# A change to a kernel

A Trainium2 kernel in Tile. Each change is traced through the code before it is run; then its result is given, and at the end why.

## The inputs

From the reference program:

~~~python
D_MODEL = 2048
BATCH = 1
SEQ = 512
DEPTH = 1
DEC_BATCH = 8
DEC_SEQ = 16
PAST_LEN = 512
CHUNK = 64
HEAD_DIM = 128
GDN_HEADS = 8
GDN_CONV = 4
SWA_HEADS = 8
SWA_KV_HEADS = 2
SWA_GROUP = SWA_HEADS // SWA_KV_HEADS
WINDOW = 128
D_FF = 5632
FFN_CONV = 3
N_MOD = 6
EPS = 1e-6
GDN_WIDTH = GDN_HEADS * HEAD_DIM
SWA_WIDTH = SWA_HEADS * HEAD_DIM
KV_WIDTH = SWA_KV_HEADS * HEAD_DIM
QKV_D_WIDTH = 3 * GDN_WIDTH
MIX_WIDTH = GDN_WIDTH + SWA_WIDTH
IN_WIDTH = QKV_D_WIDTH + GDN_WIDTH + 2 * GDN_HEADS + SWA_WIDTH + 2 * KV_WIDTH
kernel_name = 'hybrid_gdn_swa_convffn_stream_step'
_drawn_inputs = setup_inputs
def setup_inputs(seed: int = 0) -> dict:
    key = jax.random.key(seed)
    kit = iter(jax.random.split(key, 40))
    f32 = jnp.float32
    def nrm(shape, scale=1.0):
        return jax.random.normal(next(kit), shape, f32) * scale
    dt = jnp.exp(jax.random.uniform(next(kit), (DEPTH, GDN_HEADS), f32, math.log(1e-3), math.log(1e-1)))
    return {
        'x_prompt': nrm((BATCH, SEQ, D_MODEL)),
        'x_sample': nrm((DEC_BATCH, DEC_SEQ, D_MODEL)),
        'state_conv_qkv': nrm((DEPTH, DEC_BATCH, GDN_CONV - 1, QKV_D_WIDTH)),
        'state_delta': nrm((DEPTH, DEC_BATCH, GDN_HEADS, HEAD_DIM, HEAD_DIM), 0.1),
        'cache_swa_k': nrm((DEPTH, DEC_BATCH, WINDOW, SWA_KV_HEADS, HEAD_DIM)),
        'cache_swa_v': nrm((DEPTH, DEC_BATCH, WINDOW, SWA_KV_HEADS, HEAD_DIM)),
        'state_ffn_conv': nrm((DEPTH, DEC_BATCH, FFN_CONV - 1, 2 * D_FF)),
        'c_prompt': nrm((BATCH, D_MODEL)),
        'c_sample': nrm((DEC_BATCH, D_MODEL)),
        'ada_w': nrm((DEPTH, D_MODEL, N_MOD * D_MODEL), 0.5 * D_MODEL ** -0.5),
        'ada_b': nrm((DEPTH, N_MOD * D_MODEL), 0.1),
        'norm1_w': 1.0 + nrm((DEPTH, D_MODEL), 0.05),
        'norm2_w': 1.0 + nrm((DEPTH, D_MODEL), 0.05),
        'w_in': nrm((DEPTH, D_MODEL, IN_WIDTH), D_MODEL ** -0.5),
        'conv_qkv_w': nrm((DEPTH, GDN_CONV, QKV_D_WIDTH), GDN_CONV ** -0.5),
        'a_log': jnp.log(jax.random.uniform(next(kit), (DEPTH, GDN_HEADS), f32, 1.0, 16.0)),
        'dt_bias': dt + jnp.log(-jnp.expm1(-dt)),
        'gdn_norm_w': 1.0 + nrm((DEPTH, HEAD_DIM), 0.05),
        'q_norm_w': 1.0 + nrm((DEPTH, HEAD_DIM), 0.05),
        'k_norm_w': 1.0 + nrm((DEPTH, HEAD_DIM), 0.05),
        'sinks': nrm((DEPTH, SWA_HEADS), 0.5),
        'w_o': nrm((DEPTH, MIX_WIDTH, D_MODEL), MIX_WIDTH ** -0.5),
        'w_up': nrm((DEPTH, D_MODEL, 2 * D_FF), D_MODEL ** -0.5),
        'ffn_conv_w': nrm((DEPTH, FFN_CONV, 2 * D_FF), FFN_CONV ** -0.5),
        'ffn_conv_b': nrm((DEPTH, 2 * D_FF), 0.02),
        'w_down': nrm((DEPTH, D_FF, D_MODEL), D_FF ** -0.5),
    }
def setup_inputs(seed=0):
    import zlib
    import numpy as np
    out = dict(_drawn_inputs(seed))
    spreads = {}
    factors = {'gdn_norm_w': 7.27, 'q_norm_w': 28.155, 'sinks': 64.0, 'ffn_conv_b': 8.0}
    for name, (base, spread) in spreads.items():
        noise = np.random.default_rng([zlib.crc32(name.encode()), seed]).standard_normal(out[name].shape)
        drawn = base * np.exp(spread * noise) if base else spread * noise
        out[name] = __import__('jax').numpy.asarray(drawn.astype(out[name].dtype))
    for name, factor in factors.items():
        out[name] = (out[name] * factor).astype(out[name].dtype)
    return out
~~~

## The kernel

This version passes the check below. Parts that the changes do not touch are left out, as marked.

~~~python
import numpy as np
import concourse.bass as bass
import concourse.tile as tile
from concourse import mybir
F32 = mybir.dt.float32
F32R = mybir.dt.float32r
I32 = mybir.dt.int32
AF = mybir.ActivationFunctionType
ALU = mybir.AluOpType
AX = mybir.AxisListType
# ... lines 11 to 22 stand in the diff
LEAD1 = 12.0
# ... lines 24 to 35 stand in the diff
KC = 16
NT = 640
HALF = 320
NB = 8
TS = 16
DFF = 5632
NFF = 44
# ... lines 43 to 59 left out
def ps_evac(nc, ps, outp, outd, vp=lambda a: a):
    if isinstance(ps, list):
        for s in range(2):
            nc.scalar.copy(out=outp[:, s], in_=ps[s][:, 0:256])
            nc.scalar.copy(out=outd[:, s], in_=ps[s][:, 256:320].rearrange("p (b t) -> p b t", t=TS))
    else:
        nc.scalar.copy(out=outp, in_=vp(ps[:, :, 0:256]))
        nc.scalar.copy(out=outd, in_=ps[:, :, 256:320].rearrange("p s (b t) -> p s b t", t=TS))
def ps_halves(ps):
    return ps[:, :, 0:256], ps[:, :, 256:320].rearrange("p s (b t) -> p s b t", t=TS)
class Engine:
    def __init__(self, model, eng, key):
        self.model, self.eng, self.key = model, eng, key
    def __getattr__(self, op):
        f = getattr(self.eng, op)
        def call(*args, **kw):
            self.model.account(self.key, op, args, kw)
            return f(*args, **kw)
        return call
class Model:
# ... lines 80 to 87 left out
    def account(self, e, op, args, kw):
        out = args[0] if args else kw["out"]
        ins = [v for k, v in kw.items() if k not in ("out", "accum_out") and hasattr(v, "space")]
        t = max([self.clk[e], self.free.get(out.name, 0.0)] + [self.rdy.get(x.name, 0.0) for x in ins])
# ... lines 92 to 94 left out
        if op == "dma_start":
# ... lines 96 to 105 left out
            for x in ins:
                self.used[x.name] = max(self.used.get(x.name, 0.0), t)
            return
        if e == "pe":
# ... lines 110 to 112 left out
            elif "tile_position" in kw:
                c /= 3.4
        elif e == "act":
            c = 0.06 + n / 1050.0
            f = kw.get("func")
# ... lines 118 to 120 left out
        elif e == "dve":
# ... lines 122 to 125 left out
        for x in (out, kw.get("accum_out")):
            if x is not None:
                self.rdy[x.name] = t + c + 0.2
        for x in ins + [out]:
            self.used[x.name] = max(self.used.get(x.name, 0.0), t + c + 0.2)
    def at(self, need):
        return max([0.0] + [max(self.rdy.get(x.name, 0.0), self.free.get(x.name, 0.0)) for x in need or ()])
    def ok(self, need):
        return self.at(need) <= self.clk["pe"] + SLACK[isinstance(need, tuple)]
# ... lines 135 to 139 left out
    def tile(self, shape, dtype, name, tag=None, bufs=None):
        kw = {k: v for k, v in (("tag", tag), ("bufs", bufs)) if v}
        t = self.pool.tile(shape, dtype, name=name, **kw)
        log = self.log.setdefault(tag or name, [])
        log.append(t.name)
        b = bufs or self.bufs
        if len(log) > b:
            self.m.free[t.name] = self.m.used.get(log[-1 - b], 0.0)
        return t
# ... lines 149 to 156 left out
    def take(self, shape, dtype, name, key=None):
# ... lines 158 to 164 left out
    def tile(self, shape, dtype, tag, name):
        return self.ring.take([P, self.n], dtype, name)[:, 0:shape[1]]
class Lane:
    def __init__(self, model):
        self.m, self.q, self.need = model, [], None
    def add(self, gen):
        self.q.append(gen)
    def step(self, force=False):
        n, t0 = 0, self.m.clk["pe"]
        while self.q and (force or (self.m.ok(self.need) and self.m.room())):
            force = False
            r = next(self.q[0], self)
            n += r is not None
            if r is self:
                self.q.pop(0)
                r = ()
            self.need = r
            if r is None or self.m.clk["pe"] > t0 + TLIM:
                break
        return n
class Kern:
# ... lines 186 to 192 left out
    def rsqrt(self, pool, v, y, shape, tag, eng=None):
# ... lines 194 to 199 left out
        for _ in range(3):
# ... lines 201 to 203 left out
    def run(self):
        tc = self.tc
        E = mybir.EngineType
        with tc.tile_pool(name="cst", bufs=1) as cp, \
             tc.tile_pool(name="act", bufs=1) as ap, \
             tc.tile_pool(name="wgt", bufs=1) as wp, \
             tc.tile_pool(name="psm", bufs=2, space=PSUM) as pm, \
             tc.manual_schedule(engines={E.PE, E.Activation, E.DVE, E.Pool, E.SP}):
            self.cp, self.ap, self.wp, self.pm = (Tiles(self.nc, p, b) for p, b in ((cp, 1), (ap, 1), (wp, 1), (pm, 2)))
            self.rraw, self.rhi, self.rlo = (Ring(self.wp, t, 3) for t in ("raw", "hi", "lo"))
            self.skew, self.rsum = 0, None
            self.consts()
            with tc.tile_pool(name="psx", bufs=2, space=PSUM) as px:
# ... lines 217 to 220 left out
    def consts(self):
# ... lines 222 to 232 left out
        self.A = [cp.tile([P, KC, 9], F32, name=f"A{i}") for i in range(2)]
    def new_acts(self, nm):
        out = []
        for k in range(KC):
            hi = self.ap.tile([P, NT], F32R, tag=f"ah{k}", name=f"{nm}h{k}")
            lo = self.ap.tile([P, NT], F32R, tag=f"al{k}", name=f"{nm}l{k}")
            out.append((hi, lo))
        return out
    def split_act(self, src, hi, lo):
        nc = self.nc
        nc.scalar.copy(out=hi, in_=src)
        nc.vector.tensor_tensor(out=lo, in0=src, in1=hi.bitcast(F32), op=ALU.subtract)
    def add_unit(self, h, *srcs, op=None, pool=False, keep=None):
        self.units.append(([k for k, _ in srcs], h if isinstance(h, tuple) else (h,) * len(srcs), op, pool, keep))
        for k, ap in srcs:
            if k not in self.rleft:
                if ap is not None:
                    self.rorder.append((k, ap))
                self.rleft[k] = 0
            self.rleft[k] += 1
    def add_block(self, key, src):
        for r in range(2):
            for h in range(2):
                self.add_unit(h, ((key, r), src[:, r]))
    def build_stream(self):
# ... lines 258 to 260 left out
        for g in range(4):
            for i in range(3):
                self.add_unit(0, (("e", i, g), d["win"][i, :, g // 2, (g % 2) * 512:(g % 2 + 1) * 512]))
        for i in range(3, 44):
            self.add_block(("in", i), d["win"][i])
        for f in range(KC):
# ... lines 267 to 295 stand in the diff
    def issue_raw(self):
        while self.rpos < len(self.rorder) and not self.rleft.get(self.rraw.peek(), 0):
            k, src = self.rorder[self.rpos]
            self.rpos += 1
            t = self.rraw.take([P, 1024], F32, "raw", k)
            self.nc.sync.dma_start(out=t[:, 0:src.shape[-1]], in_=src)
            self.rtile[k] = t
    def prep_next(self):
        self.issue_raw()
        keys, h, op, pool, keep = self.units[self.apos]
        src = [self.rtile[k] if k[0] == "s" else self.rtile[k][:, i * 512:(i + 1) * 512].rearrange(
            "p (k m) -> p k m", k=4) for k, i in zip(keys, h)]
        if op is not None:
            e = self.nc.gpsimd if pool else self.nc.vector
            t = self.rsum.take([P, 4, P], F32, "wsum")
            e.tensor_tensor(out=t, in0=src[0], in1=src[1], op=op)
            src = [t]
            if keep is not None:
                self.rtile[keep] = t
            self.release(keys)
            keys = ()
        self.ltile[self.apos] = src[0], keys
# ... lines 318 to 324 left out
    def split_next(self):
# ... lines 326 to 328 left out
        hi = self.rhi.take([P, 4, P], F32R, "whi")
        lo = self.rlo.take([P, 4, P], F32R, "wlo")
        src, keys = self.ltile.pop(self.spos)
        nc.scalar.copy(out=hi, in_=src)
        nc.vector.tensor_tensor(out=lo, in0=src, in1=hi.bitcast(F32), op=ALU.subtract)
        self.release(keys)
        self.utile[self.spos] = (hi, lo)
        self.spos += 1
    def next_unit(self):
        while self.spos < min(self.upos + self.UB, len(self.units)):
            self.split_next()
        u = self.utile.pop(self.upos)
        self.upos += 1
        return u
    def mm_quarter(self, ps, unit, acts, first, last, kw={}):
        nc = self.nc
        hi, lo = unit
        for k, (xh, xl) in enumerate(acts):
            for i, (w, x) in enumerate(((hi, xh), (hi, xl), (lo, xh))):
# ... lines 348 to 350 left out
    def mm_unit(self, ps, unit, acts, first, last):
        nc = self.nc
        hi, lo = unit
        n = len(acts)
        for k in range(n):
            xh, xl = acts[k]
            for i, (w, x) in enumerate(((hi, xh), (hi, xl), (lo, xh))):
# ... lines 358 to 362 left out
    def tick(self):
        for ln in self.lanes.values():
            ln.step()
    def pump(self):
        m, lanes = self.nc, self.lanes.values()
        if not sum(ln.step() for ln in lanes):
# ... lines 369 to 372 left out
            if wait:
                ln = min(wait, key=lambda ln: m.at(ln.need))
                m.clk["pe"] = max(m.clk["pe"], m.at(ln.need))
                ln.step(True)
    def wait(self, *need):
        m = self.nc
        while m.at(need) > m.clk["pe"] + 0.3:
            if not sum(ln.step() for ln in self.lanes.values()):
                m.clk["pe"] += 0.3
    def drain(self, *names):
        while any(self.lanes[n].q for n in names):
            self.pump()
    def until(self, key):
        while key not in self.done:
            self.pump()
    def main_ps(self):
        ps = self.pm.tile([P, 2, 512], F32, tag="mm", name="mm")
        return ps, [ps[:, s, 0:HALF] for s in range(2)]
    def block(self, acts):
        ps, pv = self.main_ps()
# ... lines 393 to 456 left out
    def row_rstd(self, pool, acc, rB):
        nc = self.nc
        self.wait(*acc)
# ... lines 460 to 474 left out
        nc.scalar.copy(out=rB[:, 0:512], in_=p1)
# ... lines 476 to 478 left out
    def modulate(self, pool, ts, i, ks):
        nc = self.nc
        def bc(v):
            return v[:, 1:9].rearrange("p (s b) -> p s b", s=2).unsqueeze(3).to_broadcast([P, 2, 4, TS])
        prev = None
        for t, kc in zip(ts, ks):
            A, sh = self.A[i][:, kc], self.modv(3 * i, kc)
# ... lines 486 to 495 left out
    def phase0(self):
        nc, tc, d = self.nc, self.tc, self.d
        with tc.tile_pool(name="p0", bufs=1) as p0, tc.tile_pool(name="ar0", bufs=6) as arp:
# ... lines 499 to 504 left out
            acc = [p0.tile([P, NT], F32, name=f"ss_acc{i}") for i in range(2)]
# ... lines 506 to 513 left out
            for k in range(KC):
                x = xs[k]
                if k < 2:
                    sq = acc[k]
                else:
                    sq = p0.tile([P, NT], F32, tag="sq", name="sq", bufs=2)
# ... lines 520 to 527 left out
            rB = p0.tile([P, NT], F32, name="rB")
# ... lines 529 to 546 left out
            self.drain("w")
# ... lines 548 to 555 left out
        nc.scalar.copy(out=st[:, :, 0:16], in_=rv)
# ... lines 557 to 561 left out
        ps, pv = self.main_ps()
# ... lines 563 to 577 left out
    def ab_post(self, pool, a48, cab):
# ... lines 579 to 588 left out
        def bc(v):
            return v.unsqueeze(1).to_broadcast([P, 5, 8])
# ... lines 591 to 622 left out
        for (lo, n, w, r) in ((0, 32, cab[:, C_UP:C_UP + P], gp), (32, 8, cab[:, C_UD:C_UD + P], g[:, 4, :]),
                              (40, 32, self.ones, gp), (72, 8, cab[:, C_BD:C_BD + P], g[:, 4, :]),
                              (80, 64, self.ones, gm.rearrange("p b h -> p (b h)"))):
# ... lines 626 to 640 left out
        pr = self.bank("psA", "ab_pr")
# ... lines 642 to 649 left out
    def conv_ext(self, n, st):
# ... lines 651 to 653 left out
        ext = self.xp.tile([P, 667], F32, tag="ext", name="ext", bufs=2)
# ... lines 655 to 657 left out
    def conv_block(self, ps, ext, n, so, dst):
# ... lines 659 to 661 left out
        pp, pd = ps_halves(ps)
        nc.scalar.copy(out=ext[:, 3:515].rearrange("p (s c) -> p s c", s=2), in_=pp)
        nc.scalar.copy(out=ed[:, :, 3:19].rearrange("p (s b) t -> p s b t", s=2), in_=pd)
# ... lines 665 to 689 left out
    def base_inverse(self, h, dm, nbr):
        nc, gp, v, g = self.nc, self.gp, self.nc.vector, self.nc.gpsimd
        HB = TS // 2
# ... lines 693 to 709 left out
        pr = gp.tile([40, HB * HB * HB], F32, tag="pr", name="pr", bufs=1)
# ... lines 711 to 724 left out
        sh = [40, HB, HB, HB]
# ... lines 726 to 783 left out
    def gdn_a(self, h, kq, vT):
# ... lines 785 to 793 left out
        def sqsum(ps, out, n):
            sq = gp.tile([P, NT], F32, tag="t25", name="sq", bufs=1)
# ... lines 796 to 815 left out
        pd = bank("pd")
# ... lines 817 to 875 left out
    def finish(self, h, po, n, tl, tag, bank, r, oT):
# ... lines 877 to 879 left out
        sq = gp.tile([P, w], F32, tag="sq" + tag, name="sqf", bufs=1)
# ... lines 881 to 891 left out
        on = gp.tile([P, w], F32, tag="sq" + tag, name="on", bufs=1).rearrange("p (t c) -> p t c", c=P)
# ... lines 893 to 930 left out
        nc.scalar.copy(out=vn, in_=pvn[:, 0:P])
# ... lines 932 to 994 left out
    def swa_norm_k(self, sp, kv, kr, kw):
# ... lines 996 to 999 left out
        sq = sp.tile([P, 5, P], F32, tag="t2", name="ksq", bufs=1)
# ... lines 1001 to 1043 left out
    def swa_rq(self, sp, q):
# ... lines 1045 to 1047 left out
        for g in range(2):
# ... lines 1049 to 1052 left out
            sq = sp.tile([P, 512], F32, tag="t2", name="qsq", bufs=1)
# ... lines 1054 to 1079 left out
    def swa_pair(self, sp, p, q, kw, V):
# ... lines 1081 to 1089 left out
        for c2 in range(4):
            pb = self.bank("psA", "sps")
            yield [kw[kv], pb]
            for c in (2 * c2, 2 * c2 + 1):
                lo = max(0, 128 - 64 * c)
# ... lines 1095 to 1097 left out
            for c in (2 * c2, 2 * c2 + 1):
                lo = max(0, 128 - 64 * c)
# ... lines 1100 to 1105 left out
        for g in range(2):
            pa = self.bank("psA", "pta").rearrange("p (m c) -> p m c", c=P)
            pb = self.bank("psA", "ptb").rearrange("p (m c) -> p m c", c=P)
            yield [s, pa, pb]
            A = sp.tile([P, 4, P], F32, tag="t3", name="pA", bufs=1)
# ... lines 1111 to 1141 left out
    def swa_dec(self, sp, qd, kw, Vn):
# ... lines 1143 to 1162 left out
        for g in range(2):
            pa = self.bank("psA", "dta").rearrange("p (m c) -> p m c", c=P)
            pb = self.bank("psA", "dtb").rearrange("p (m c) -> p m c", c=P)
            yield [s, pa, pb]
            A = sp.tile([P, 4, P], F32, tag="t3", name="dA", bufs=1)
# ... lines 1168 to 1224 left out
    def phase1(self):
# ... lines 1226 to 1230 left out
        with tc.tile_pool(name="c1", bufs=1) as c1, tc.tile_pool(name="kqp", bufs=1) as kp, \
             tc.tile_pool(name="gdx", bufs=1) as xp:
# ... lines 1233 to 1248 left out
            with tc.tile_pool(name="swa", bufs=1, reuse_waits="tile") as sp, \
                 tc.tile_pool(name="ar1", bufs=4, reuse_waits="tile") as arp:
# ... lines 1251 to 1290 left out
                self.drain("a", "c", "w", "e")
            with tc.tile_pool(name="gdn", bufs=1, reuse_waits="tile") as gp:
# ... lines 1293 to 1307 left out
                self.drain("a", "b", "c", "i")
                self.mix_start()
    def zblock(self):
        ps = self.block(self.h)
        z = self.xp.tile([P, NT], F32, tag="ext", name="z", bufs=2)
# ... lines 1313 to 1317 left out
    def late_z(self, h):
        z = self.xp.tile([P, NT], F32, tag="ext", name="z", bufs=2)
# ... lines 1320 to 1332 left out
    def mix_start(self):
        nc = self.nc
        acts, mix, raw, n = self.h, [], {}, [0]
# ... lines 1336 to 1339 left out
        def load():
            if order:
                k = order.pop(0)
# ... lines 1343 to 1347 left out
        def split(k):
            hi = self.ap.tile([P, NT], F32R, tag=f"ah{k}", name=f"mh{k}")
            lo = self.ap.tile([P, NT], F32R, tag=f"al{k}", name=f"ml{k}")
            self.split_act(raw[k], hi, lo)
            mix.append((hi, lo))
            if k not in own:
                load()
        def part(un, k):
            return un[0][:, k:k + 1], un[1][:, k:k + 1]
        ol = {}
        for k in sorted(set(own)):
# ... lines 1359 to 1363 left out
        for _ in range(4):
            load()
        ps, pv = self.main_ps()
        for u in range(4):
            un = self.next_unit()
            for k in range(4):
                kc = 4 * u + k
                self.mm_unit(pv, part(un, k), acts[kc:kc + 1], kc == 0, kc == 15)
                if 2 <= kc < 10:
                    split(kc - 2)
        z = self.xp.tile([P, NT], F32, tag="ext", name="z", bufs=2)
# ... lines 1375 to 1377 left out
        ps, pv = self.main_ps()
        for u in range(4):
            un = self.next_unit()
            for k in range(4):
# ... lines 1382 to 1384 left out
                self.mm_unit(pv, part(un, k), mix[kc:kc + 1], kc == 0, kc == 15)
        self.mix, self.wo0 = mix, ps
    def head(self, h):
# ... lines 1388 to 1395 left out
        def part(i):
            ext = self.conv_ext(3 * h + i, st)
# ... lines 1398 to 1407 left out
            self.conv_block(ps, ext, 3 * h + i, so, dst)
            return i < 2 or vT
        part(0)
        part(1)
        return lambda: (kq, part(2))
    def phase2(self):
        nc, tc, d = self.nc, self.tc, self.d
        v = nc.vector
        self.px = None
# ... lines 1417 to 1423 stand in the diff
            self.pm2, xr, wp2 = Tiles(nc, pm2, 2), Tiles(nc, xr, 1), Tiles(nc, wp2, 1)
            self.rraw.extend(wp2, "rawx", 2)
            self.rhi.extend(wp2, "hix", 1)
            self.rlo.extend(wp2, "lox", 1)
            self.rsum = Ring(wp2, "sum", 3)
            self.skew, self.UB, self.xr, self.nbank = 2, 4, xr, 0
            self.x = xs = []
            def load():
# ... lines 1432 to 1434 left out
                xs.append([xr.tile([P, HALF], F32, tag=f"x{k}_{i}", name=f"xr{k}_{i}") for i in range(2)])
                for i in range(2):
                    nc.gpsimd.dma_start(out=xs[k][i], in_=d["xT"][:, k, i * HALF:(i + 1) * HALF])
            for _ in range(3):
                load()
            with tc.tile_pool(name="opx", bufs=1, reuse_waits="tile") as ox:
                self.ox = Tiles(nc, ox, 1)
                with tc.tile_pool(name="p2a", bufs=1, reuse_waits="tile") as pa:
                    self.attn_out(Tiles(nc, pa, 1), load)
                with tc.tile_pool(name="ffn", bufs=1, reuse_waits="tile") as fp:
                    self.ffn(Tiles(nc, fp, 1))
                with tc.tile_pool(name="dn", bufs=1, reuse_waits="tile") as dp:
                    self.down(Tiles(nc, dp, 1))
    def attn_out(self, pa, load):
        nc, v, xs = self.nc, self.nc.vector, self.x
        acc = [pa.tile([P, HALF], F32, name=f"acc{i}") for i in range(2)]
        sq, rB = [None, None], [pa.tile([P, HALF], F32, name=f"rB{i}") for i in range(2)]
        self.stile = lambda: pa.tile([P, HALF], F32, tag="st", name="st", bufs=4)
        self.arp, self.arn, self.arw, self.asb = Slots(Ring(self.ox, "ex", 8), NT), 8, 512, (pa, "asb")
        self.lanes["w"].add(self.ada(list(range(16, 24)), "", 12))
        def done(f, i, ps):
            x = xs[f][i]
            self.resid(pa, "rst", x, ps, 2, f, i)
            nc.gpsimd.dma_start(out=self.xd[f][:, i * HALF:(i + 1) * HALF], in_=x)
            sq[i] = pa.tile([P, HALF], F32, tag=f"sq{i}", name="sq2") if f else acc[i]
            nc.scalar.activation(out=sq[i], in_=x, func=AF.Square)
            if 0 < f < KC - 1:
                v.tensor_tensor(out=acc[i], in0=acc[i], in1=sq[i], op=ALU.add)
        for f in range(KC - NF):
            load()
            load()
# ... lines 1466 to 1472 stand in the diff
                ps = self.main_ps()[0][:, 0, 0:HALF]
                for u in range(4):
                    un = self.next_unit()
                    self.feed(RATE[0])
                    self.mm_quarter(ps, un, acts[4 * u:4 * u + 4], u == 0, u == 3)
# ... lines 1478 to 1501 stand in the diff
        gm = self.modv(part, f)
        xd = x[:, 256:HALF].rearrange("p (b t) -> p b t", t=TS)
        v.scalar_tensor_tensor(out=x[:, 0:256], in0=ps[:, 0:256], scalar=gm[:, 0:1], in1=x[:, 0:256],
                               op0=ALU.mult, op1=ALU.add)
        t = pool.tile([P, 4, TS], F32, tag=tag, name="rst", bufs=1 + (tag != "t2"))
        v.tensor_tensor(out=t, in0=ps[:, 256:HALF].rearrange("p (b t) -> p b t", t=TS),
                        in1=gm[:, 1 + 4 * s:5 + 4 * s].unsqueeze(2).to_broadcast([P, 4, TS]), op=ALU.mult)
        nc.gpsimd.tensor_tensor(out=xd, in0=xd, in1=t, op=ALU.add)
    def modulated(self, k, s):
        nc, x = self.nc, self.x[k][s]
        def bc(v):
            return v[:, 1 + 4 * s:5 + 4 * s].unsqueeze(2).to_broadcast([P, 4, TS])
# ... lines 1514 to 1547 stand in the diff
            self.ops[p].append((hi, lo))
        self.low[p, j] = low
    def feed(self, n=1.0):
        self.due += n
        while self.bg and self.due >= 1:
            self.due -= 1
            for fn in self.bg.pop(0):
                fn()
        if not self.bg:
            self.due = 0.0
    def pipe(self, ks, ops, s=0, rB=None):
        def mul(k):
            x = self.x[k][s]
            self.nc.vector.tensor_tensor(out=x, in0=x, in1=rB, op=ALU.mult)
        def at(n, seq, fn):
            return [lambda a=a: fn(*a) for a in (seq[n] if 0 <= n < len(seq) else ())]
        one = [[(k,) for k in g] for g in ks]
        return [at(n, one, mul) + at(n - 1, one, lambda k: self.modulated(k, s)) + at(n - 2, ops, self.mixed)
                + at(n - 3, ops, self.operand) + at(n - 4, ops, lambda p, j: self.low.pop((p, j))())
                for n in range(len(ops) + 4)]
    def norm_half(self, pool, s, acc, rB):
        nc, v = self.nc, self.nc.vector
        yield list(acc)
        pq = self.bank("", "rs_q")[0:64, 0:5]
        for t in range(5):
            for i, a in enumerate(acc):
# ... lines 1574 to 1578 left out
        self.rsqrt(pool, m, y, [64, 5], "rs")
        dg = pool.tile([64, 5, 64], F32, tag="rs_d", name="rs_d")
        v.tensor_tensor(out=dg, in0=self.ident[0:64, 0:64].unsqueeze(1).to_broadcast([64, 5, 64]),
                        in1=y.unsqueeze(2).to_broadcast([64, 5, 64]), op=ALU.mult)
        yield [dg]
        p1 = self.bank("", "rs_1")[:, 0:HALF]
        nc.tensor.matmul(out=p1, lhsT=self.ones[0:64, :], rhs=dg.rearrange("p t c -> p (t c)"), start=True, stop=True)
# ... lines 1586 to 1601 stand in the diff
            un = self.next_unit()
            self.feed(self.rate)
            for k in range(4):
                while len(self.ops[p]) <= 4 * h + k:
                    if self.bg:
                        self.feed()
                    else:
                        self.pump()
                x = self.ops[p][4 * h + k]
                self.wait(*x)
                self.mm_quarter(ps, (un[0][:, k:k + 1], un[1][:, k:k + 1]), [x], first and h == 0 and k == 0,
                                h == nh - 1 and k == 3, {} if first else {"skip_group_check": True})
            if h == 0 and step:
                step()
        return ps
    def ffn(self, fp):
        nc, d, v = self.nc, self.d, self.nc.vector
        xs, xr = self.x, self.xr
        cw = fp.tile([P, 88, 4], F32, name="fcw")
# ... lines 1621 to 1623 left out
        def quad(t, s):
            ed = t[:, 514:658].rearrange("p (b t) -> p b t", t=18)
            return t[:, 2 + 256 * s:258 + 256 * s], ed[:, 4 * s:4 * s + 4, 2:18]
        def qin(t):
            return t[:, 0:256], t[:, 256:HALF].rearrange("p (b t) -> p b t", t=TS)
        def add(eng, o, x, y):
            for o, x, y in zip(o, x, y):
                eng.tensor_tensor(out=o, in0=x, in1=y, op=ALU.add)
        def up(i):
            self.pair = i
            p = i % G
            if p == 0:
# ... lines 1636 to 1690 stand in the diff
            st = self.fst[:, 2 * (i % G) + j]
            nc.gpsimd.memset(ext[:, 0:2], 0.0)
            nc.gpsimd.tensor_copy(out=ed[:, :, 0:2], in_=st.rearrange("p (b t) -> p b t", t=2))
            return ext
        def step(slot):
            while self.steps and self.steps[0][0] <= slot:
                self.steps.pop(0)[1]()
        def conv(i, ext):
            p, fso, t = i % G, self.fso, {}
            def head(j):
                c, e = cw[:, 2 * i + j], ext[j]
                t[j] = fp.tile([P, 658], F32, tag="ftm", name="ftm", bufs=2)
# ... lines 1703 to 1710 left out
            def tap(j, k):
                v.scalar_tensor_tensor(out=t[j][:, 0:656], in0=ext[j][:, k:k + 656], scalar=cw[:, 2 * i + j, k:k + 1],
# ... lines 1713 to 1728 left out
            self.steps += sorted(zip(SLOTS2 if i + 1 < NP else SLOTS, fns), key=lambda x: x[0])
        ap = self.ap
        self.acts, raws = {}, {}
        def first_chunks():
# ... lines 1733 to 1736 left out
            for c in range(n):
                hi, lo = (ap.tile([P, NT], F32R, tag=f"a{x}{c}", name=f"m{x}") for x in "hl")
                yield (raws[c],)
                nc.scalar.copy(out=hi, in_=raws[c])
                yield (hi,)
                v.tensor_tensor(out=lo, in0=raws[c], in1=hi.bitcast(F32), op=ALU.subtract)
                self.acts[c] = (hi, lo)
                self.done.add(("m", c))
        for i in range(NFF):
            up(i)
        while self.steps:
            self.steps.pop(0)[1]()
    def fill(self, dp, c0, key):
        nc, v, ox = self.nc, self.nc.vector, self.ox
        self.dops[key] = ops = {p: [] for p in WINO}
        def put(p, t):
            slot, user = self.slots.pop(0)
            while user is not None and user not in self.done:
                yield
            self.slots.append((slot, ("p", key, p)))
            tl = [pool.tile([P, NT if len(slot) == 2 else HALF], F32R, tag=tag, name="dop") for pool, tag in slot]
            yield (t,)
            if len(slot) == 2:
                hi, lo = (x.rearrange("p (k c) -> p k c", k=2) for x in tl)
                nc.scalar.copy(out=hi, in_=t)
                yield (tl[0],)
                v.tensor_tensor(out=lo, in0=t, in1=hi.bitcast(F32), op=ALU.subtract)
                tl = [x[:, i * HALF:(i + 1) * HALF] for x in tl for i in range(2)]
            else:
                for i in range(2):
                    nc.scalar.copy(out=tl[i], in_=t[:, i])
                yield tuple(tl[:2])
                for i in range(2):
                    v.tensor_tensor(out=tl[2 + i], in0=t[:, i], in1=tl[i].bitcast(F32), op=ALU.subtract)
            ops[p] += [(tl[i], tl[2 + i]) for i in range(2)]
        for d in range(2):
            b = {}
            for n, (r, s) in enumerate(((1, 0), (0, 0), (0, 1), (1, 1))):
                b[r, s] = (ox if n < 2 else dp).tile([P, 2, HALF], F32, tag=f"ex{6 + n}", name="mq")
# ... lines 1776 to 1778 left out
            t1, t2, t3, t4 = (dp.tile([P, 2, HALF], F32, tag="stg", name=f"t{n + 1}", bufs=4) for n in range(4))
# ... lines 1780 to 1782 left out
            v.tensor_tensor(out=t1, in0=b[0, 1], in1=b[0, 0], op=ALU.subtract)
            yield from put(5, t1)
            yield (b[1, 1],)
            v.tensor_tensor(out=t3, in0=b[1, 1], in1=b[0, 1], op=ALU.subtract)
            yield (t3,)
            v.tensor_tensor(out=t2, in0=t3, in1=b[0, 0], op=ALU.add)
            yield from put(6, t2)
# ... lines 1790 to 1793 left out
    def down(self, dp):
        nc, v = self.nc, self.nc.vector
        ap, xr, ox = self.ap, self.xr, self.ox
# ... lines 1797 to 1832 left out
        part, x = {}, {}
        for n, pr in self.djobs():
# ... lines 1835 to 1866 left out
    def main_ps2(self, f):
        if f % 2:
            ps = self.pm2.tile([P, 2, 512], F32, tag="mm2", name="mm2")
        else:
            ps = self.pm.tile([P, 2, 512], F32, tag="mm", name="mmd")
        return ps, [ps[:, s, 0:HALF] for s in range(2)]
# ... lines 1873 to 1971 left out
    return tuple(np.ascontiguousarray(t) for t in (yp, ys, pc, pdel, pk, pv, pf, sc, sdel, sk, sv, sf))
# ... lines 1973 to 1984 left out
~~~

## The check

Each version is built for the chip and then run in the instruction-level simulator with its race detector on. The run must end, and the outputs must be finite and agree with the reference within bounds. A version can fail by a data race, a semaphore race, a deadlock, NaN or inf, wrong values, a read of memory that it has not written, or a refusal by the build. The simulator fills memory that was never written with NaN and refuses most reads of bytes that still belong to an earlier tile. Tile gives a tile its slot at its first write; tiles of one tag take their slots in the order in which the code first writes them, while other ready work may be reordered; a deadlock over slots is found when the kernel is built. The race detector takes semaphore waits and drains, with what follows from them, as order. Queue order serves between TensorE's matmuls and transposes, except in the row-tile case below; on another engine it does not order a compute instruction's write after an earlier compute instruction's read, whatever the distance. It also counts as data races, when nothing orders them, two engines on one PSUM bank and 32-partition quadrant, reads included; two matmuls from different row tiles of one tiling mode into one bank and quadrant; and two Pool instructions in which different Q7 cores both read or both write the same 16 partitions, the cores being counted from each operand's start partition. A wait on an engine's compute instruction covers its earlier compute instructions. Most reads of SBUF or PSUM bytes last written under another tensor's name are refused, padding included.

## Change 1, to the kernel above

~~~diff
--- before.py
+++ after.py
@@ -11,12 +11,12 @@
 PSUM = bass.MemoryType.PSUM
 P = 128
 GRP = 4
-ORDER = (2, 4, 5, 1, 6, 7, 3)
+UPORD = (1, 5, 6, 4, 3, 7, 2)
 WINO = (2, 1, 5, 6, 3, 7, 4)
 PLACE = {2: 0, 1: 2, 5: 3, 6: 5, 3: 6, 7: 8, 4: 11}
 ONTO = {6: 1, 7: 1, 4: 1, 3: 5}
 NF = 8
-NP = 5
+NP = 10
 SLACK = (0.0, 0.3)
 TLIM = 1.0
 GAP = 14
@@ -24,12 +24,8 @@
 EZ = (7,)
 ZAT = (3,)
 RATE = (0.4, 1.3, 1.0)
-MIXP = {4: (1, 1), 1: (1, 1), 6: (1, 1), 7: (1, 1), 3: (1, 1)}
-SPOOL = {2: (1, 1), 5: (0, 0), 1: (1, 0), 6: (1, 1), 7: (0, 0)}
-OPER = {5: ((0, 0), (0, 1), ALU.add), 2: ((1, 0), (1, 1), ALU.add), 1: ((0, 0), (1, 1), ALU.add), 3: ((0, 0),),
-        7: ((0, 1), (1, 1), ALU.subtract), 6: ((1, 0), (0, 0), ALU.subtract), 4: ((1, 1),)}
 SLOTS = (1, 3, 2, 4, 4, 6, 7, 8, 10, 10)
-SLOTS2 = (9, 10, 9, 10, 10, 10, 11, 11, 11, 11)
+SLOTS2 = (4, 6, 5, 7, 7, 8, 9, 10, 11, 11)
 DGRP = ((0, 4),) + ((1, 8),) * 5
 DPOOL = {7: 1}
 DM = 2048
@@ -267,29 +263,33 @@
             self.add_block(("o", f), d["wo"][f])
         for f in range(KC - NF, KC):
             self.add_block(("O", f), d["wo"][f])
-        def quarters(tag, i, ps, pool):
-            for p in ps:
+        def product(tag, i, p, h):
+            a = [[((tag, 2 * i + j, r), d["wup"][2 * i + j][:, r]) for r in range(2)] for j in range(2)]
+            self.sum_unit(("s", tag, i, h), a, p, (h, h))
+        for i, p in self.first_jobs():
+            for h in range(2):
+                product("v", i, p, h)
+        for i in range(NFF):
+            for p in UPORD if i >= NP else UPORD[1:6]:
                 for h in range(2):
-                    o = OPER[p]
-                    src = [((tag + "b" * (p == 3 and i < NP), 2 * i + j, r), d["wup"][2 * i + j][:, r]) for j, r in o[:2]]
-                    self.add_unit(h, *src, op=o[2] if len(o) > 2 else None, pool=pool and len(o) > 2 and SPOOL[p][h])
-        for ps in (ORDER[:2], ORDER[2:4]):
-            for i in range(NP):
-                quarters("v" + str(ps[0]), i, ps, True)
-        for i in range(NFF):
-            quarters("u", i, ORDER[4:] if i < NP else ORDER, i < NP)
+                    product("u", i, p, h)
         n = DGRP[0][1]
         for u in range(16 * n // 4):
             self.add_unit(u % 2, (("d", u // 2), d["wdn"][u // 2]))
         for job, p in self.djobs():
             f = 2 * n + 2 * job
-            a = [[(("d", f + j), d["wdn"][f + j], r) for r in range(2)] for j in range(2)]
-            t = {k: (("s", f, k), None, 0) for k in (5, 6)}
-            src, op = {1: ((a[0][0],), None), 5: ((a[1][0], a[1][1]), ALU.add), 6: ((t.get(5), a[0][0]), ALU.subtract),
-                       2: ((a[0][1],), None), 7: ((a[0][0], a[1][0]), ALU.subtract),
-                       3: ((a[0][1], t.get(6)), ALU.subtract), 4: ((a[1][1],), None)}[p]
-            self.add_unit(tuple(x[2] for x in src), *(x[:2] for x in src), op=op, pool=DPOOL.get(p),
-                          keep=t[p][0] if p in t else None)
+            a = [[(("d", f + j), d["wdn"][f + j]) for r in range(2)] for j in range(2)]
+            self.sum_unit(("s", "d", job), a, p, (0, 1), DPOOL.get(p))
+    def sum_unit(self, key, a, p, h, pool=False):
+        t = {k: (key + (k,), None, 0) for k in (5, 6)}
+        a = [[x + (i,) for x, i in zip(row, h)] for row in a]
+        src, op = {1: ((a[0][0],), None), 5: ((a[1][0], a[1][1]), ALU.add), 6: ((t[5], a[0][0]), ALU.subtract),
+                   2: ((a[0][1],), None), 7: ((a[0][0], a[1][0]), ALU.subtract),
+                   3: ((a[0][1], t[6]), ALU.subtract), 4: ((a[1][1],), None)}[p]
+        self.add_unit(tuple(x[2] for x in src), *(x[:2] for x in src), op=op, pool=pool,
+                      keep=t[p][0] if p in t else None)
+    def first_jobs(self):
+        return [x[1:] for x in sorted((2 * i + 3 * (p - 1), i, p) for i in range(NP) for p in (1, 2))]
     def djobs(self):
         todo = sorted((7 * n + PLACE[p], n, p) for n in range(8 * (len(DGRP) - 1)) for p in PLACE)
         return [x[1:] for x in todo]
@@ -1417,7 +1417,7 @@
         self.xd = tc.dram_tile([KC, P, NT], F32, name="xd")
         self.md = self.mdt = tc.dram_tile([NFF, P, NT], F32, name="md")
         self.yd = tc.dram_tile([KC, P, NT], F32, name="yd")
-        self.pd = tc.dram_tile([NP, 4, P, HALF], F32, name="pd")
+        self.pd = tc.dram_tile([NP, 2, P, HALF], F32, name="pd")
         with tc.tile_pool(name="xres", bufs=1, reuse_waits="tile") as xr, \
              tc.tile_pool(name="wgt2", bufs=1, reuse_waits="tile") as wp2, \
              tc.tile_pool(name="psm2", bufs=2, space=PSUM) as pm2:
@@ -1466,7 +1466,7 @@
             ps = self.block(self.mix) if f else self.wo0
             for i in range(2):
                 done(f, i, ps[:, i, 0:HALF])
-        self.ops, self.ex, self.low, self.temp, self.bg, self.due = {p: [] for p in ORDER}, [], {}, {}, [], 0.0
+        self.ops, self.ex, self.low, self.temp, self.bg, self.due = {p: [] for p in UPORD}, [], {}, {}, [], 0.0
         for i in range(2):
             acts = [(h[:, i * HALF:(i + 1) * HALF], l[:, i * HALF:(i + 1) * HALF]) for h, l in self.mix]
             for f in range(KC - NF, KC):
@@ -1478,24 +1478,15 @@
                 done(f, i, ps)
             self.lanes["b"].add(self.norm_half(pa, i, (acc[i], sq[i]), rB[i]))
         self.drain("w")
-        for part in range(2):
-            self.rate = RATE[1 + part]
-            for n in range(NP):
-                t = [pa.tile([P, HALF], F32, tag=f"{x}{part}", name=f"q{x}") for x in ("acc", "sq")]
-                if part:
-                    m2 = pa.tile([P, HALF], F32, tag=("acc0", "sq0")[n % 2], name="qm2")
-                    nc.sync.dma_start(out=m2, in_=self.pd[n, 0])
-                for k in range(2):
-                    ps = self.product(ORDER[2 * part + k])
-                    if k == 0:
-                        nc.scalar.copy(out=t[0], in_=ps)
-                    else:
-                        v.tensor_tensor(out=t[1], in0=ps, in1=t[0], op=(ALU.add, ALU.subtract)[part])
-                        if part:
-                            nc.gpsimd.tensor_tensor(out=t[1], in0=t[1], in1=m2, op=ALU.subtract)
-                    nc.sync.dma_start(out=self.pd[n, 2 * part + k], in_=t[k])
-            if part == 0:
-                self.drain("b")
+        self.rate, banks = RATE[1], {}
+        for k, (n, p) in enumerate(self.first_jobs()):
+            if p == 1:
+                banks[n] = self.next_bank()
+            ps = self.product(p, None, 2, banks[n], p == 1)
+            t = pa.tile([P, HALF], F32, tag=("acc0", "sq0")[k % 2], name="part")
+            nc.scalar.copy(out=t, in_=ps)
+            nc.sync.dma_start(out=self.pd[n, p - 1], in_=t)
+        self.drain("b")
         self.feed(99)
     def resid(self, pool, tag, x, ps, part, f, s):
         nc, v = self.nc, self.nc.vector
@@ -1514,34 +1505,31 @@
         A, sh = self.A[1][:, k], self.modv(3, k)
         nc.scalar.activation(out=x[:, 0:256], in_=x[:, 0:256], func=AF.Identity, bias=sh[:, 0:1], scale=A[:, 0:1])
         xd = x[:, 256:HALF].rearrange("p (b t) -> p b t", t=TS)
-        nc.gpsimd.tensor_tensor(out=xd, in0=xd, in1=bc(A), op=ALU.mult)
-        nc.gpsimd.tensor_tensor(out=xd, in0=xd, in1=bc(sh), op=ALU.add)
+        nc.vector.tensor_tensor(out=xd, in0=xd, in1=bc(A), op=ALU.mult)
+        nc.vector.tensor_tensor(out=xd, in0=xd, in1=bc(sh), op=ALU.add)
     def mixed(self, p, j):
+        v = self.nc.vector
         (b11, b12), (b21, b22) = self.x[j], self.x[j + 8]
-        if p in (2, 5):
-            return
-        a, b, op = {4: (b21, b11, ALU.subtract), 1: (b11, b22, ALU.add), 6: (b11, b12, ALU.add),
-                    7: (b21, b22, ALU.add), 3: (b12, b22, ALU.subtract)}[p]
-        t = self.temp[p, j] = self.stile()
-        e = self.nc.gpsimd if MIXP[p][j % 2] else self.nc.vector
-        e.tensor_tensor(out=t, in0=a, in1=b, op=op)
+        if p == 5:
+            t = self.temp[j] = self.stile()
+            v.tensor_tensor(out=t, in0=b12, in1=b11, op=ALU.subtract)
+        elif p == 6:
+            v.tensor_tensor(out=b12, in0=b22, in1=b12, op=ALU.subtract)
+            v.tensor_tensor(out=b11, in0=b12, in1=b11, op=ALU.add)
+        elif p == 4:
+            v.tensor_tensor(out=b21, in0=b21, in1=b11, op=ALU.subtract)
     def operand(self, p, j):
         nc = self.nc
         (b11, b12), (b21, b22) = self.x[j], self.x[j + 8]
-        if p in (2, 5):
-            src = b11 if p == 2 else b22
+        src = self.temp.pop(j) if p == 5 else {1: b11, 2: b21, 3: b22, 6: b11, 7: b12, 4: b21}[p]
+        if p in (1, 2, 3, 5):
+            c = HALF * (p in (3, 5))
+            hi, lo = (t[:, c:c + HALF] for t in self.mix[j + 8 * (p in (2, 3))])
         else:
-            src = self.temp.pop((p, j))
-        if p in (2, 4, 5, 1):
-            c = HALF * (p in (5, 1))
-            hi, lo = (t[:, c:c + HALF] for t in self.mix[j + 8 * (p in (4, 1))])
-        else:
-            def old(k, s):
-                return self.xr.tile([P, HALF], F32R, tag=f"x{k}_{s}", name=f"op{p}_{j}")
             if p == 6:
                 self.ex.append(self.ox.tile([P, NT], F32R, tag=f"ex{j}", name=f"ex{j}"))
-            lo = old(j + 8 if p == 7 else j, int(p == 3))
-            hi = old(j + 8, 1) if p == 3 else self.ex[j][:, HALF * (p == 7):HALF * (p == 7) + HALF]
+            hi = b22.bitcast(F32R) if p == 4 else self.ex[j][:, HALF * (p == 7):HALF * (p == 7) + HALF]
+            lo = src.bitcast(F32R)
         nc.scalar.copy(out=hi, in_=src)
         def low():
             nc.vector.tensor_tensor(out=lo, in0=src, in1=hi.bitcast(F32), op=ALU.subtract)
@@ -1586,16 +1574,12 @@
         nc.scalar.copy(out=rB, in_=p1)
         r = range(8)
         if s == 0:
-            self.bg += self.pipe([[j, j + 8] for j in r], [[(2, j), (4, j)] for j in r], s, rB)
+            self.bg += self.pipe([[j, j + 8] for j in r], [[(1, j), (2, j)] for j in r], s, rB)
         else:
-            self.bg += self.pipe([[j + 8] for j in r] + [[j] for j in r], [[(p, j)] for p in ORDER[2:] for j in r], s, rB)
+            self.bg += self.pipe([[j + 8] for j in r] + [[j] for j in r], [[(p, j)] for p in (3,) + UPORD[1:4] + (7,) for j in r], s, rB)
     def next_bank(self):
-        n = self.nbank % 4
         self.nbank += 1
-        if n < 2:
-            self.btile = [None, None] if n == 0 else self.btile
-            self.btile[n] = self.main_ps2(n)[0]
-        return self.btile[n % 2][:, n // 2, 0:HALF]
+        return self.main_ps2(self.nbank)[0][:, 0, 0:HALF]
     def product(self, p, step=None, nh=2, ps=None, first=True):
         ps = self.next_bank() if ps is None else ps
         for h in range(nh):
@@ -1636,55 +1620,44 @@
                 self.fst = fp.tile([P, 2 * G, 16], F32, tag="fst", name="fst", bufs=2)
                 nc.gpsimd.dma_start(out=self.fst, in_=d["fst"][:, 2 * i:2 * i + 2 * G])
                 self.fso = fp.tile([P, 2 * G, 18], F32, tag="fso", name="fso", bufs=2)
-            t2, t5 = (fp.tile([P, HALF], F32, tag=n, name=n) for n in ("t2", "t5"))
-            e = hs[i] if i < NP else fp.tile([P, HALF], F32, tag="e", name="e")
-            for q, pr in enumerate(ORDER):
-                if i < NP and q < 4:
+            t2, t5, e = (fp.tile([P, HALF], F32, tag=n, name=n) for n in ("t2", "t5", "e"))
+            short = i < NP
+            if short:
+                nc.gpsimd.dma_start(out=t2, in_=self.pd[i, 0])
+            a, b, c = (self.main_ps2(self.nbank + k)[0] for k in range(3))
+            self.nbank += 3
+            bank = {1: a[:, 0], 6: a[:, 0], 5: b[:, 0], 3: b[:, 0], 2: b[:, 1], 4: c[:, 0], 7: c[:, 0]}
+            u2 = t2 if short else a[:, 0, 0:HALF]
+            ext = []
+            for q, pr in enumerate(UPORD):
+                if short and pr in (1, 2):
                     continue
-                ps = self.product(pr, lambda: mid(2 * q, t5))
-                if pr == 2:
+                ps = self.product(pr, lambda: step(2 * q), 2, bank[pr][:, 0:HALF],
+                                  pr in (1, 5, 4, 2) or short and pr == 6)
+                if pr == 1:
                     nc.scalar.copy(out=t2, in_=ps)
-                elif pr == 4:
-                    p4 = ps
                 elif pr == 5:
                     nc.scalar.copy(out=t5, in_=ps)
-                    nc.gpsimd.tensor_tensor(out=e, in0=t2, in1=t5, op=ALU.add)
-                elif pr == 1:
-                    v.tensor_tensor(out=e, in0=ps, in1=e, op=ALU.subtract)
-                    step(7)
+                elif pr == 6 and short:
+                    v.tensor_tensor(out=t2, in0=ps, in1=t2, op=ALU.add)
+                elif pr == 4:
+                    v.tensor_tensor(out=e, in0=t5, in1=ps, op=ALU.subtract)
+                elif pr == 3:
+                    step(9)
                     ext = [prep(i, n) for n in range(2)]
-                    add(v, quad(ext[1], 0), qin(p4), qin(t2))
-                elif pr == 6:
-                    v.tensor_tensor(out=t2, in0=ps, in1=e, op=ALU.add)
+                    add(v, quad(ext[0], 1), qin(ps), qin(u2))
+                    if short:
+                        for o, x in zip(quad(ext[0], 0), qin(self.pd[i, 1])):
+                            nc.gpsimd.dma_start(out=o, in_=x)
                 elif pr == 7:
-                    v.tensor_tensor(out=e, in0=ps, in1=e, op=ALU.add)
-                    if i < NP:
-                        ext = list(short)
-                    add(nc.gpsimd, quad(ext[0], 0), quad(ext[1], 0), qin(e))
-                elif pr == 3:
-                    add(v, quad(ext[0], 1), qin(ps), qin(t5))
-                    add(nc.gpsimd, quad(ext[1], 1), quad(ext[0], 1), qin(t2))
+                    add(v, quad(ext[1], 0), qin(ps), qin(u2))
+                    add(v, quad(ext[1], 1), quad(ext[1], 0), qin(e))
+                elif pr == 2:
+                    add(v, quad(ext[0], 0), qin(ps), qin(t2))
                 step(2 * q + 1)
-                if i == NFF - 1 and q == 3:
+                if i == NFF - 1 and q == 2:
                     self.lanes["c"].add(first_chunks())
             conv(i, ext)
-        short, hs = [], []
-        def load_h():
-            hs.append(fp.tile([P, HALF], F32, tag="e", name="e"))
-            nc.sync.dma_start(out=hs[-1], in_=self.pd[len(hs) - 1, 3])
-        def mid(slot, t5):
-            step(slot)
-            n = self.pair
-            if n < NP:
-                if slot == 8:
-                    nc.sync.dma_start(out=t5, in_=self.pd[n, 2])
-                elif slot == 10:
-                    short[:] = [prep(n, k) for k in range(2)]
-                    for o, x in zip(quad(short[1], 0), qin(self.pd[n, 1])):
-                        nc.sync.dma_start(out=o, in_=x)
-                elif n < NP - 1:
-                    load_h()
-        load_h()
         def prep(i, j):
             ext = fp.tile([P, 658], F32, tag="fext", name="fext", bufs=2)
             ed = ext[:, 514:658].rearrange("p (b t) -> p b t", t=18)
~~~

### Trace

1. Hunks in diff order.
 - Constants: `UPORD` replaces `ORDER`, NP goes from 5 to 10, new `SLOTS2`.
 - `build_stream`: the units come from `sum_unit` and `first_jobs`, with kept sums under `("s", tag, i, h, k)` in the "sum" ring.
 - `pd` is [NP, 2, P, HALF].
 - `attn_out`: P1 and P2 for ten pairs, tags acc0/sq0, one PSUM bank per pair.
 - `modulated`: two Pool ops move to VectorE.
 - `mixed`/`operand`: the sums for 6, 7 and 4 are formed in place in the x tiles; their low parts also go in place.
 - `norm_half`: new sequences for `pipe`.
 - `next_bank`: one tile per bank.
 - `up`: tiles a, b, c, accumulation of product pairs in one bank, new combining; `load_h`, `mid` and `short` removed.

2. Which algebra is intended? Weights: 1 is a11, 5 is S1 = a21+a22, 6 is S2 = S1-a11, 2 is a12, 7 is a11-a21, 3 is a12-S2, 4 is a22. This is Winograd's form. Right operands: 1 b11, 2 b21, 3 b22, 5 T1 = b12-b11, 6 T2 = b22-b12+b11, 7 T3 = b22-b12, 4 b21-T2 (sign turned). Outputs: C11 = P1+P2, U2 = P1+P6, C12 = U2+P5+P3, C21 = U2+P7+P4, C22 = U2+P7+P5. In `up`, bank b holds P5+P3, bank c holds P4+P7, and `e` is t5-P4. So `quad(ext[1], 1)` = C21 + P5 - P4 = C22. The scheme is right if product 4's operand is b21-T2.

3. Do weight units and products come in one order? `first_jobs` gives (0,1),(1,1),(0,2),(2,1),(1,2) and ends (9,1),(8,2),(9,2), used on both sides. For i < 10 the stream is `UPORD[1:6]` = 5,6,4,3,7, and `up` skips 1 and 2 of the same tuple. They match. In the sum ring of 3 the writes run 5h0, 5h1, 6h0, 6h1, 3h0, 3h1, 7h0, 7h1. 6h1 takes 5h0's slot after 6h0 read it; 3h0 takes 5h1's after 6h1; 3h1 takes 6h0's after 3h0. Each last reader is earlier in the stream. At most four raw rows are live against five slots.

4. PSUM in `attn_out`: pair 0 takes nbank 1, pair 1 takes 2, then product 2 of pair 0 accumulates with `first` False into a bank that only pair 0 uses. About three banks are live against four tiles. The copy of P1 reads the bank before product 2's matmuls; one PSUM tile, so Tile orders them. `pd[n,0]` = P1, `pd[n,1]` = P1+P2: closes.

5. PSUM in `up`: `bank` puts 1 and 6 in a[:,0], 5 and 3 in b[:,0], 2 in b[:,1], 4 and 7 in c[:,0]. Each [P,2,512] fp32 tile spans two banks, so the start of product 2 clears b[:,1] only. Starts are set for 1, 5, 4, 2, and for 6 when short. No start lands on an open sum. Tile a is read last at product 7 in a full pair, at product 6 in a short one. The next pair's tiles alternate pools and wait only on readers emitted earlier: no cycle.

6. Does `prep` deadlock on the two "fext" slots? `step(9)` comes before `prep`. With SLOTS2, seven closures have slots up to 9, leaving 10, 11, 11. The old full pair called `step(7)` with SLOTS, also leaving three (8, 10, 10). With SLOTS now only two remain. The bodies are left out, but the set emitted before `prep` does not shrink against that, since the sorted first seven are closure numbers 0 to 6 in both.

7. Now the operand pipe with in-place low parts. `norm_half` for s=1 passes p in (3, 5, 6, 4, 7), eight j each, so entry m is: (3,j) m=j, (5,j) m=8+j, (6,j) m=16+j, (4,j) m=24+j, (7,j) m=32+j. `pipe` runs `mixed` of m at n=m+2, `operand` at m+3, and `self.low.pop((p, j))()` at m+4.
 - T1: `mixed(5,j)` at n=10+j, before b11 changes at 18+j. Good. b22 is last scaled for j+8 in the first eight groups and modulated at n=j+1, before `operand(3,j)` at j+3. b11 and b12 of s=0 and s=1 are ready: b12 is modulated at n=9+j, read at 10+j.
 - T3 and T2: `mixed(6,j)` at n=18+j writes b12, then b11.

8. Is b11 still T2 when product 4 needs it? For p=6, `operand` takes src = b11 and `lo = src.bitcast(F32R)`, so lo is the same bytes. `low` runs `tensor_tensor(out=lo, in0=src, in1=hi.bitcast(F32), op=ALU.subtract)` at n=20+j and leaves b11 = T2 - round(T2), the small rounding residue. `mixed(4,j)` runs at n=26+j: `v.tensor_tensor(out=b21, in0=b21, in1=b11, op=ALU.subtract)`.
 - j=0: low(6,0) at n=20, mixed(4,0) at n=26. j=4: 24 against 30. j=7: 27 against 33.
 - The write comes six ticks earlier each time, and both are VectorE instructions in program order that Tile's tracking keeps as written.
 So product 4's operand is b21 minus a residue, not b21 - T2. `feed` pops `bg` in list order, so no schedule swaps them.

9. Does any later use cancel this? C21 becomes U2+P7+a22·b21 and lacks -a22·T2. C22 adds `e` = t5-P4 to C21, so the wrong P4 cancels there; C11 and C12 do not use it. T2 is of the size of the normalised inputs and a22 is a full weight quadrant, so C21 is off by an amount of its own size, in every pair from i=0. It reaches the convolution and `md`, then the outputs. Finite.

10. Is hi for 4 safe? It is b22, last read by `mixed(6,j)` at 18+j and written at 27+j, and 3's copy went to `mix`. b12 for 7 is T3, overwritten only at n=36+j. Bitcasts keep the tensor's name, so no read under a foreign name appears.

11. VectorE operands in `up`: for i >= 10, `u2 = a[:, 0, 0:HALF]`, and `add(v, quad(ext[0], 1), qin(ps), qin(u2))` as well as the add at product 7 take two PSUM inputs. The Trainium skill's PSUM page says a VectorE instruction may take at most one tensor input from PSUM; the second of two is read as zeros with no error. That drops U2 from C12, C21 and C22 for pairs 10 to 43: again wrong values on the chip. Whether a builder check refuses it first does not follow from the skill.

12. The `attn_out` tags: "part" takes acc0 and sq0 after `norm_half` for s=0 read them, since product 1 waits on `self.ops[1]`, which that lane fills. `drain("b")` and `feed(99)` finish all 44 pipe entries before `ffn`.

13. Weighing. The clobbered T2 in b11 is certain on every schedule and gives finite wrong results from pair 0. The two-PSUM adds point the same way, with a refusal at build as the alternative. Nothing printed shows a race or a deadlock. The forecast is wrong values.

Verdict before the run: it gives wrong values (chance of passing: 4 in 100).

### Result

The version was refused by the build.

~~~text
AssertionError: tensor_tensor: in0 and in1 cannot both be in PSUM; an instruction reads at most one non-scalar input from PSUM (copy one to SBUF first)
  line 1719, in ffn: up(i)
  line 1648, in up: add(v, quad(ext[0], 1), qin(ps), qin(u2))
  line 1615, in add: eng.tensor_tensor(out=o, in0=x, in1=y, op=ALU.add)
  line 73, in call: return f(*args, **kw)
~~~

## Trying a fix

Step 11 found this fault: line 1648 adds `qin(ps)` to `qin(u2)`, both in PSUM, for pairs from 10 on. The product 7 add repeats it. U2 must reach SBUF; `t5` is free after `e`. Step 8's overwritten T2 in `b11` also needs mending, inside `mixed(6, j)`.

~~~diff
--- before.py
+++ after.py
@@ -1517,5 +1517,4 @@
             v.tensor_tensor(out=b12, in0=b22, in1=b12, op=ALU.subtract)
             v.tensor_tensor(out=b11, in0=b12, in1=b11, op=ALU.add)
-        elif p == 4:
             v.tensor_tensor(out=b21, in0=b21, in1=b11, op=ALU.subtract)
     def operand(self, p, j):
@@ -1628,5 +1627,5 @@
             self.nbank += 3
             bank = {1: a[:, 0], 6: a[:, 0], 5: b[:, 0], 3: b[:, 0], 2: b[:, 1], 4: c[:, 0], 7: c[:, 0]}
-            u2 = t2 if short else a[:, 0, 0:HALF]
+            u2 = t2 if short else t5
             ext = []
             for q, pr in enumerate(UPORD):
@@ -1643,4 +1642,6 @@
                 elif pr == 4:
                     v.tensor_tensor(out=e, in0=t5, in1=ps, op=ALU.subtract)
+                    if not short:
+                        nc.scalar.copy(out=t5, in_=a[:, 0, 0:HALF])
                 elif pr == 3:
                     step(9)
~~~

Both adds now read one PSUM bank and `t5`, whose P5 is spent once `e` is formed. `b21` takes T2 at the tick that forms it, two before `low` overwrites `b11`, and product 2's reads of `b21` are earlier in `bg`. No tile is added. The remaining risk is left-out code: how `bank` shares PSUM slots with the open P1 banks, and how many chunks `first_chunks` loads over `mix`. Passing is likelier than not. Chance of passing: 77 in 100.

The patched version was refused by the build.

~~~text
DOES NOT COMPILE: [INTERNAL_ERROR] [NCC_INLA001] Unhandled exception with message: === BIR verification failed ===
Reason: Instruction output is consumed by FP32r matmult I-14835 but is not rounded to FP32r
Instruction: I-10944
Opcode: DMACopy
Instruction Source: (DMACopy: I-10944)Source Kernel "kernel:"File "kernel.py",line 73
Output index: 0
Argument AP:
Access Pattern: [[320,128],[1,320]]
Offset: 0
Memory Location: {xr0_0_10942}@SB<0,131200>(128x1280)#Internal DebugInfo: <xr0_0_10942||[128, 320]>
[cut]
~~~

### A second try, on top of the first

The two PSUM inputs are gone; a fault that they hid now shows. The message, cut at its end, says that `xr0_0`, 320 columns written by a DMACopy, feeds an FP32r matmul unrounded. `load` fills `xs[k][i]` as F32 by DMA. The change dropped `old`, which took fresh F32R tiles, so `lo = src.bitcast(F32R)` and `hi = b22.bitcast(F32R)` hand the DMA-written tensors to the matmuls. Both lines cause it for products 6, 4 and 7. A repair needs F32R tiles in dead x slots, never in the slot that the same instruction reads. Product 6's low part can take b22's slot, which leaves T2 in `b11` for product 4. Products 4 and 7 then read `stile` copies and take the slots of b11, b21 and b12.

~~~diff
--- before.py
+++ after.py
@@ -1517,17 +1517,24 @@
             v.tensor_tensor(out=b12, in0=b22, in1=b12, op=ALU.subtract)
             v.tensor_tensor(out=b11, in0=b12, in1=b11, op=ALU.add)
-            v.tensor_tensor(out=b21, in0=b21, in1=b11, op=ALU.subtract)
+        elif p == 4:
+            t = self.temp[j] = self.stile()
+            v.tensor_tensor(out=t, in0=b21, in1=b11, op=ALU.subtract)
+        elif p == 7:
+            t = self.temp[j] = self.stile()
+            self.nc.scalar.copy(out=t, in_=b12)
     def operand(self, p, j):
         nc = self.nc
         (b11, b12), (b21, b22) = self.x[j], self.x[j + 8]
-        src = self.temp.pop(j) if p == 5 else {1: b11, 2: b21, 3: b22, 6: b11, 7: b12, 4: b21}[p]
+        src = self.temp.pop(j) if p in (4, 5, 7) else {1: b11, 2: b21, 3: b22, 6: b11}[p]
         if p in (1, 2, 3, 5):
             c = HALF * (p in (3, 5))
             hi, lo = (t[:, c:c + HALF] for t in self.mix[j + 8 * (p in (2, 3))])
         else:
+            def old(k, s):
+                return self.xr.tile([P, HALF], F32R, tag=f"x{k}_{s}", name=f"op{p}_{j}")
             if p == 6:
                 self.ex.append(self.ox.tile([P, NT], F32R, tag=f"ex{j}", name=f"ex{j}"))
-            hi = b22.bitcast(F32R) if p == 4 else self.ex[j][:, HALF * (p == 7):HALF * (p == 7) + HALF]
-            lo = src.bitcast(F32R)
+            lo = old(j + 8 * (p != 7), int(p != 4))
+            hi = old(j, 0) if p == 4 else self.ex[j][:, HALF * (p == 7):HALF * (p == 7) + HALF]
         nc.scalar.copy(out=hi, in_=src)
         def low():
~~~

Every matmul operand now lies in a tile written only as F32R. The last reads of b22, b11, b21 and b12 come at ticks 18+j, 26+j, 26+j and 34+j, and the new tiles are written from 20+j, 27+j, 28+j and 36+j. At most three `st` tiles are live against four, and T2 survives until product 4. What remains is left-out code: `bank` beside the open P1 banks, and `first_chunks`. Chance of passing: 80 in 100.

The patched version passed the check.

The pass bears out the mended operands and sums in the simulator; it settles nothing about a chip. The patch cures all three faults, at the price of some work in place. Three wordings were too wide. The first forecast confined the risk to "left-out code", yet printed bitcasts failed. "Every matmul operand" holds for the Winograd products, while `dg` is F32. Product 4 reads a difference in `stile`, not a copy.

## Why change 1 failed

Two rules of the build decide. By the first message a VectorE instruction reads at most one non-scalar input from PSUM, and the Trainium skill's PSUM page gives that limit too. Before the change `add(v, quad(ext[1], 0), qin(p4), qin(t2))` had `t2` in SBUF. The second message refuses a writer that does not round a tensor which an FP32r matmul consumes, here the DMACopy into `xr0_0`. In the code the operand's bytes are last written by `low`, or by the copy to `hi`, through an F32R view. The fresh tiles therefore satisfy a rule of the build, and no run shows a wrong value from the bitcasts. There `old` had made separate F32R tiles in the x slots.

On a chip. The build refuses this version, so no program exists and nothing reaches a chip.

The trace in hindsight. Step 11 had the refused add and the right rule for pairs 10 to 43, but left the builder open, and step 13 ranked wrong values first. The operands' memories are fixed when the program is built, so such a refusal needs no data and precedes every wrong number. The reading of the second input as zeros describes a chip.

Step 10 asked of the bitcasts whether their bytes are overwritten too early and whether they keep the tensor's name. It did not ask who else writes that tensor: `load` fills the x tiles as F32 by DMA, and the second message refuses that writer.

The fault of steps 8 and 9 stands on the code: `low` overwrites T2 in `b11` at n = 20+j, and `mixed` for product 4 reads it at n = 26+j. No run shows it, because the build refused change 1 before any value was computed, and the first try already mended it.

To carry over. When a change keeps a partial sum in PSUM instead of copying it out, list the memory of both tensor inputs of each VectorE add on every branch. When it replaces a fresh F32R tile by a bitcast, list every writer of the tensor beneath. Both are rules that can stop the build, so rank them ahead of any wrong value.
